# A change to a kernel

A Trainium2 kernel in raw Bass. Each change is traced through the code before it is run; then its result is given, and at the end why.

## The inputs

From the reference program:

~~~python
D_MODEL = 1024
BATCH = 1
SEQ = 256
DEPTH = 2
GDN_HEADS = 4
GDN_DK = 128
GDN_DV = 128
GDN_CHUNK = 64
CONV_K = 4
MLA_HEADS = 8
MLA_Q_LORA = 384
MLA_KV_LORA = 256
MLA_NOPE = 128
MLA_ROPE = 64
MLA_DV = 128
ROPE_THETA = 10000.0
Q_BLOCK = 128
LRU_WIDTH = 512
LRU_BLOCKS = 8
LRU_BW = LRU_WIDTH // LRU_BLOCKS
RG_C = 8.0
RMS_EPS = 1e-6
L2_EPS = 1e-6
GDN_WIDTH = GDN_HEADS * GDN_DV
MLA_WIDTH = MLA_HEADS * MLA_DV
MIX_WIDTH = GDN_WIDTH + MLA_WIDTH + LRU_WIDTH
MLA_QK = MLA_NOPE + MLA_ROPE
IN_SPLITS = (GDN_HEADS * GDN_DK, GDN_HEADS * GDN_DK, GDN_WIDTH, GDN_HEADS, GDN_HEADS, GDN_WIDTH,
             MLA_Q_LORA, MLA_KV_LORA, MLA_ROPE, MLA_WIDTH,
             LRU_WIDTH, LRU_WIDTH)
IN_WIDTH = sum(IN_SPLITS)
CHUNK = 64
N_MEM = 256
N_A_LAYERS = DEPTH // 2
N_B_LAYERS = DEPTH - N_A_LAYERS
MAIN_WIDTH = 3 * D_MODEL // 4
MEM_WIDTH = D_MODEL // 4
MIX_WIDTH_2 = MAIN_WIDTH + MEM_WIDTH
HG_HEAD_DIM = 128
HG_HEADS = MAIN_WIDTH // HG_HEAD_DIM
FOX_HEAD_DIM = 64
def setup_inputs(seed=0):
    out = dict(first_inputs(seed))
    for name, value in second_inputs(seed + 1).items():
        if name != "x":
            out[name + "_2"] = value
    return out
def setup_inputs(seed=0):
    import zlib
    import numpy as np
    out = dict(_drawn_inputs(seed))
    spreads = {}
    factors = {'norm_gain': 5.493,
     'gdn_out_norm': 8.0,
     'mla_q_norm': 8.0,
     'mla_kv_norm': 8.0,
     'lru_conv_b': 2.764,
     'lru_b_r': 8.0,
     'lru_b_i': 8.0,
     'final_norm': 4.451,
     'ffn1_norm_2': 4.717,
     'mix_norm_2': 3.845,
     'mem_norm_2': 8.0,
     'mem_q_gain_2': 8.0,
     'mem_k_gain_2': 8.0,
     'hgrn_o_gain_2': 5.598,
     'fox_q_gain_2': 22.896,
     'kv_norm_2': 8.0,
     'fox_f_bias_2': 5.795,
     'fox_k_gain_2': 8.0,
     'ffn2_norm_2': 5.61}
    for name, (base, spread) in spreads.items():
        noise = np.random.default_rng([zlib.crc32(name.encode()), seed]).standard_normal(out[name].shape)
        drawn = base * np.exp(spread * noise) if base else spread * noise
        out[name] = __import__('jax').numpy.asarray(drawn.astype(out[name].dtype))
    for name, factor in factors.items():
        out[name] = (out[name] * factor).astype(out[name].dtype)
    return out
~~~

## The kernel

This version passes the check below. Parts that the changes do not touch are left out, as marked.

~~~python
from contextlib import ExitStack
import numpy as np
# ... lines 3 to 8 stand in the diff
AX = mybir.AxisListType.X
P = 128
S = 256
NT = S // P
D = 1024
KD = D // P
DFF = 2816
# ... lines 16 to 19 left out
H_F = 12
# ... lines 21 to 23 left out
SLOT = 2048
RING = 4
OFF = dict(gq=0, gk=512, gv=1024, ab=1536, gz=1544, mq=2056, mkv=2440, mkr=2696, mz=2760, lx=3784, lz=4296)
CONST = {}
def constant_array():
    cols = []
    def put(name, a):
        a = np.asarray(a, np.float32).reshape(a.shape[0], -1)
        full = np.zeros((P, a.shape[1]), np.float32)
        full[: a.shape[0]] = a
        start = sum(c.shape[1] for c in cols)
        CONST[name] = (start, start + a.shape[1])
        cols.append(full)
# ... lines 37 to 53 left out
    put("rot", rot)
    inv = (np.float32(1.0) / (np.float32(10000.0) ** (np.arange(0, ROPE, 2, dtype=np.float32) / np.float32(ROPE)))).astype(np.float32)
    ang = (np.arange(S, dtype=np.float32)[:, None] * inv[None, :]).astype(np.float32)
# ... lines 57 to 66 stand in the diff
def vector_array(p):
    cols = []
    def put(name, a):
        VEC[name] = (sum(c.shape[1] for c in cols), a.shape[1])
        cols.append(np.ascontiguousarray(a, np.float32))
    def feat(v):
        return v.reshape(-1, P).T
    def rows(v):
# ... lines 75 to 104 left out
        for half in range(2):
# ... lines 106 to 159 left out
def weight_blocks(w):
# ... lines 161 to 163 left out
    for st in schedule():
# ... lines 165 to 167 left out
        elif kind == "proj":
            _, l, name, j = st
# ... lines 170 to 178 left out
        elif kind == "outp":
            src = (w["w_out"] if st[1][0] == "h" else w["w_out_2"])[int(st[1][1])]
            for b in range(st[2] // 2):
                out.append(((st, b), src[2 * b * P:(2 * b + 2) * P, :].rearrange("(k p) n -> p k n", p=P), (2, D)))
        elif kind == "ffn":
            l = int(st[1][2])
            n = st[1][:2].replace("f", "ffn")
            pairs = DFF // 256
            def down(j):
                src = w[f"{n}_w_down_2"][l][256 * j:256 * j + 256, :]
# ... lines 189 to 210 left out
        self.at = {}
        self.bank = {}
        self.freed = {}
class Steps:
    def __init__(self, eng, name, sems, new):
        self.eng, self.name, self.sems, self.new = eng, name, sems, new
        self.count, self.waited, self.sem = {}, {}, None
    def stage(self, label, st=None):
        self.sem = f"{self.name}_{label}"
    def wait_ge(self, name, value):
        if self.waited.get(name, 0) < value:
            self.eng.wait_ge(self.sems(name), value)
            self.waited[name] = value
    def mark(self, *keys, frees=None, used=None):
        n = self.count[self.sem] = self.count.get(self.sem, 0) + 1
        for key in keys + ((("used", used),) if used is not None else ()):
            assert key not in self.new.at or self.new.at[key][0] == self.sem, key
            self.new.at[key] = (self.sem, n)
        if frees is not None:
            self.new.freed.setdefault(frees, []).append((self.sem, n))
        return self.sems(self.sem), 1
    def last(self):
        return self.sem, self.count[self.sem]
def two_blocks(nc, w, out, old):
    new = Known()
# ... lines 236 to 241 stand in the diff
        def sems(name):
            if name not in sem_of:
                sem_of[name] = ctx.enter_context(nc.semaphore(name))
# ... lines 245 to 262 stand in the diff
            return const[0:rows, a:b]
        def V(name):
            a, n = VEC[name]
# ... lines 266 to 271 stand in the diff
            if at is None:
                at = top[0]
                top[0] += n
                assert top[0] <= ARENA, top[0]
            v = arena[:, at:at + n]
            names = "abcd"[:len(dims)]
            if len(dims) > 1:
                v = v.rearrange(f"p ({' '.join(names)}) -> p {' '.join(names)}", **dict(zip(names[1:], dims[1:])))
            return v
# ... lines 281 to 308 left out
        qg = view(4, P)
        sq = view(2, 2, S)
# ... lines 311 to 345 stand in the diff
            v = small[:, col[0]:col[0] + n]
            col[0] += n
# ... lines 348 to 369 left out
        zf = scol(2, 12)
        def wslot(key):
# ... lines 372 to 377 stand in the diff
            v = b[:, 0:n]
            if len(dims) > 1:
                names = "abcd"[:len(dims)]
                v = v.rearrange(f"p ({' '.join(names)}) -> p {' '.join(names)}", **dict(zip(names[1:], dims[1:])))
            return v
# ... lines 383 to 388 left out
        before = dict(zip(norms, [None] + norms))
# ... lines 390 to 392 left out
        def att_of(name):
            if name[0] == "m":
                return dict(pairs=4, pb=pbuf, pt=ptbuf, causal=True, scale=float(NOPE + ROPE) ** -0.5, v=vv, wide=True)
            if name[0] == "e":
                return dict(pairs=2, pb=pb2, pt=pt2, causal=False, scale=0.125, v=vm, wide=False)
            return dict(pairs=6, pb=pb2, pt=pt2, causal=True, scale=0.125, v=vf, wide=False)
        def kw(name, t):
            return (t + 1) * P if att_of(name)["causal"] else S
        PRODUCER = {"gq": 0, "gk": 4, "gv": 8, "lx": 12}
        GATES = {"gz": 0, "mz": 4, "lz": 12}
# ... lines 403 to 409 stand in the diff
            return qp[:, i, :] if i < 5 else None
        def mixed_keys(id):
            if id[0] == "h":
                l = int(id[1])
                return [("ma", l, n) for n in range(2)] + [("mb", f"m{l}", hp) for hp in range(4)] + [("mc", l)]
            l = int(id[1])
            if l == 0:
                return [("hom", n, g) for n in range(2) for g in range(2)] + [("mb", f"e{l}", hp) for hp in range(2)]
            return [("mb", "x", hp) for hp in range(6)] + [("mb", f"e{l}", hp) for hp in range(2)]
# ... lines 419 to 424 left out
        def _(sp_eng):
            sy = Steps(sp_eng, "sp", sems, new)
            sp_eng.dma_start(x[:, :, :], w["x"].rearrange("b (t p) d -> p (b t) d", p=P)).then_inc(sems("x_in"), 16)
            sp_eng.dma_start(const[:, :], w["const"]).then_inc(sems("const_in"), 16)
            sp_eng.dma_start(vec[:, :], w["vec"]).then_inc(sems("vec_in"), 16)
# ... lines 430 to 442 stand in the diff
            sy.wait_ge(*at(("outp_x", "f21")))
            sp_eng.dma_start(out.rearrange("b (t p) d -> p (b t) d", p=P), x[:, :, :]).then_inc(sems("out_written"), 16)
            sp_eng.wait_ge(sems("out_written"), 16)
        @block.tensor
        def _(eng):
            pe = Steps(eng, "pe", sems, new)
            use = [None] * 8
            age = list(range(8))
            clock = [8]
            def group(key, among=range(8)):
                b = min(among, key=lambda i: age[i])
# ... lines 454 to 482 stand in the diff
                if id == "n0":
                    eng.wait_ge(sems("const_in"), 16)
                pe.wait_ge(*at(("xs", id)))
                for g in range(KD // 2):
                    b = group(("nt", id, g))
                    for kk in range(2):
                        for t in range(NT):
                            ins = eng.transpose(b[:, kk * S + t * P:kk * S + t * P + P],
# ... lines 491 to 515 stand in the diff
                    for g in range(2):
                        ins = mm(b[:, g * S:g * S + S], wv[:, g, i * P:i * P + P], cq[:, 12 + i, :])
                    ins.then_inc(*pe.mark(("lru", l, i), **dict(used=st) if i == 3 else {}))
            def st_decay(st):
# ... lines 520 to 528 left out
                for t in range(2):
# ... lines 530 to 540 stand in the diff
                for p in range(4):
# ... lines 542 to 544 left out
                for n in range(2):
                    b = group(("vT", l, n))
                    pe.wait_ge(*at(("silu", l, 2)))
# ... lines 548 to 559 left out
            def st_gdn_a(st):
                _, l, n = st
# ... lines 562 to 576 left out
            def st_tri(st):
                _, l, n, s = st
# ... lines 579 to 593 left out
            def st_gdn_o(st):
                _, l, n = st
# ... lines 596 to 629 left out
                b = group(("on", l, n))
# ... lines 631 to 637 stand in the diff
                    for k in range(3):
                        ins = mm(b[:, f * S:f * S + S], wv[:, k, 192 * f:192 * f + 128], mqkv[:, k, :], k == 0, k == 2)
# ... lines 640 to 644 left out
                ins.then_inc(*pe.mark(("ur", l, hp), used=st))
            def st_rot(st):
                _, l, i = st
                pe.wait_ge(*at(("qr", l, i)))
                b = group(("rot", l, i))
# ... lines 650 to 656 stand in the diff
                    for g in range(2):
                        for k in range(2):
                            c = 256 * (2 * f + g)
                            ins = mm(b[:, g * S:g * S + S], wv[:, k, c:c + P], mqkv[:, 3 + k, :], k == 0, k == 1)
# ... lines 661 to 667 left out
            def st_att(st):
                _, name, hp = st
                a = att_of(name)
                def scores(t):
                    wd = kw(name, t)
                    tok = slice(t * P, t * P + P)
                    for f in range(2):
                        b = group(("sc", name, hp, t, f))
                        o = b[:, 0:wd]
                        half = slice(64 * f, 64 * f + 64)
# ... lines 678 to 714 left out
                for t in range(NT):
                    nk = kw(name, t) // P
                    pe.wait_ge(*at(("pts", name, hp, t)))
                    for f in range(2):
                        h = 2 * hp + f if a["wide"] else hp
                        for kt in range(nk):
                            ins = mm(b[:, f * S + t * P:f * S + t * P + P], a["v"][:, kt, h * P:h * P + P],
# ... lines 722 to 733 stand in the diff
                    group(("acc", st[1], j), among=[4 + j])
            def st_outp(st):
# ... lines 736 to 745 stand in the diff
                need_xT(id)
                open_acc(st)
                for j in range(pairs + 1):
# ... lines 749 to 764 stand in the diff
            def st_memq(st):
# ... lines 766 to 768 left out
                mm(b[:, :], C("ones64"), sq2[:, 1, :, :].rearrange("p a b -> p (a b)")).then_inc(*pe.mark(("mqn", l)))
            def st_px(st):
                id = dict(pa="mix0", pb="mix1", pk="kv")[st[0]]
# ... lines 772 to 782 stand in the diff
                    b = group(("kdT", g))
                    for h in range(n):
                        ins = eng.transpose(b[:, h * P:h * P + P], kd[:, a + h, :], ident)
                    ins.then_inc(*pe.mark(("kdT", g)))
                for g, (a, n) in enumerate(((0, 4), (4, 2))):
# ... lines 788 to 833 left out
            def st_fox_d(st):
# ... lines 835 to 842 left out
                for u in range(2):
# ... lines 844 to 855 stand in the diff
                       outp=st_outp, final=None, ffn=st_ffn, memkv=st_memkv, memq=st_memq, pa=st_px, pb=st_px, pk=st_px,
                       hg_f=None, hg_state=st_hg_state, hg_level=st_hg_level, hg_o=st_hg_o, fox_q=st_fox_norm,
                       fox_k=st_fox_norm, fox_d=st_fox_d)
            for st in sched:
                pe.stage(st[0], st)
                if PEX[st[0]]:
                    PEX[st[0]](st)
# ... lines 863 to 869 stand in the diff
                kw_ = dict(bias=small_lnq()) if extra else {}
                A(dst, dst, ACT.Exp, scale=-0.5, **kw_).then_inc(*ac.mark(*((key,) if key else ())))
                ac.wait_ge(*ac.last())
            def st_norm(st):
                id = st[1]
                if id == "n0":
# ... lines 876 to 882 stand in the diff
                if before[id]:
                    ac.wait_ge(*at(("nt", before[id], KD // 2 - 1)))
                if id == "mix0":
                    ac.wait_ge(*at(("lbm",)))
                    A(lb[:, 1, :], lb[:, 0, :], ACT.Exp).then_inc(*ac.mark(("lbe",)))
                    ac.wait_ge(*ac.last())
                for t in range(NT):
                    A(xs_of(st)[:, t, :], src_of(st)[:, t, :], ACT.Square, accum_out=ss[:, t:t + 1]).then_inc(*ac.mark())
                    ac.wait_ge(*ac.last())
# ... lines 892 to 901 stand in the diff
                if chain:
                    ac.wait_ge(*ac.last())
            def softplus_exp(tag):
                ac.wait_ge(*at((tag, "abs")))
                A(sp[:, 1, 0:spn[tag]], sp[:, 1, 0:spn[tag]], ACT.Exp, scale=-1.0).then_inc(*ac.mark((tag, "e")))
# ... lines 907 to 917 left out
            def st_proj(st):
                _, l, name, j = st
                n = blocks[block_no[st]][2][1]
                nf = max(1, n // P)
                src = ps(st, nf, S)
# ... lines 923 to 958 left out
            def st_decay(st):
# ... lines 960 to 963 left out
                src = v[:, 0:8].rearrange("p (a b) -> p a b", a=2)
# ... lines 965 to 1003 left out
            def st_gdn_a(st):
                _, l, n = st
                g = ("kT", l, n)
                copy(ktm[:, n], g, ps(g, 4, P), ("ktm", l, n))
            def st_tri(st):
                _, l, n, s = st
# ... lines 1010 to 1013 left out
            def st_gdn_o(st):
                _, l, n = st
# ... lines 1016 to 1018 left out
                    copy(St, ("S", l), ps(("S", l), 4, P), ("St", l))
# ... lines 1020 to 1026 left out
            def st_uq(st):
                _, l, hp = st
# ... lines 1029 to 1035 left out
            def st_ukv(st):
                _, l, j = st
# ... lines 1038 to 1044 left out
            def st_att(st):
                _, name, hp = st
                a = att_of(name)
                for t in range(NT):
                    wd = kw(name, t)
                    ac.wait_ge(*at(("max", name, hp, t)))
                    for f in range(2):
                        dst = a["pb"][:, t, f, 0:wd]
                        if name[0] == "e":
# ... lines 1054 to 1056 left out
                            src, fr = ps(g, wd), dict(frees=g)
                        else:
                            src, fr = dst, {}
# ... lines 1060 to 1066 left out
                    copy(a["pt"][:, t, 0:nk], g, ps(g, nk, 2, P), ("pts", name, hp, t))
            def st_ffn(st):
# ... lines 1069 to 1077 stand in the diff
                copy(vm, ("mv", l), ps(("mv", l), 2, 256), ("vm", str(l)))
                g = ("mkn", l)
                ac.wait_ge(*at(g))
                rsqrt(rn2[:, 0], ps(g, 2, S), 64, True, frees=g, key=("mkrn", l))
            def st_memq(st):
                l = st[1]
                g = ("mqn", l)
                ac.wait_ge(*at(g))
# ... lines 1086 to 1091 stand in the diff
                    ac.wait_ge(*at(st))
                    A(hE[:, two, :], v, ACT.Exp, scale=-1.0).then_inc(*ac.mark(frees=st))
                    ac.wait_ge(*ac.last())
                    A(hE[:, two, :], hE[:, two, :], ACT.Ln, bias=1.0).then_inc(*ac.mark())
                    ac.wait_ge(*ac.last())
                    A(hE[:, two, :], hE[:, two, :], ACT.Exp, scale=-1.0).then_inc(*ac.mark(("sig", j)))
# ... lines 1098 to 1110 left out
                    copy(vf[:, :, 256 * j:256 * j + 256], st, ps(st, 2, 256), ("vf", j))
# ... lines 1112 to 1131 left out
            def st_hg_o(st):
                n = st[1]
                for g, m in enumerate((4, 2)):
                    gk = ("ho", n, g)
                    dst = sq2[:, g, :, :].rearrange("p a b -> p (a b)")[:, 0:m * P]
# ... lines 1137 to 1160 left out
            X = dict(norm=st_norm, ab=st_ab, proj=st_proj, lru=st_lru, decay=st_decay, l2=st_l2, mla_norm=st_mla_norm,
                     gdn_a=st_gdn_a, tri=st_tri, gdn_o=st_gdn_o, uq=st_uq, rot=None, ukv=st_ukv, att=st_att,
                     outp=None, final=None, ffn=st_ffn, memkv=st_memkv, memq=st_memq, pa=st_px, pb=st_px, pk=st_px,
                     hg_f=st_hg_f, hg_state=st_hg_state, hg_level=st_hg_level, hg_o=st_hg_o, fox_q=st_fox_norm,
                     fox_k=st_fox_norm, fox_d=st_fox_d)
            for st in sched:
                ac.stage(st[0], st)
                if st[0] == "final":
                    ac.wait_ge(*at(("x_ready", "final")))
                    for t in range(NT):
                        A(xs2[:, t, :], x[:, t, :], ACT.Square, accum_out=ss[:, t:t + 1]).then_inc(*ac.mark())
                        ac.wait_ge(*ac.last())
                    rsqrt(rstd, ss, D, True, key=("rstd", "final"))
                elif X[st[0]]:
                    X[st[0]](st)
        @block.vector
# ... lines 1177 to 1182 stand in the diff
                dv.wait_ge(*dv.last())
                TTs(sp[:, 1, 0:n], sp[:, 0, 0:n], z, ALU.max).then_inc(*dv.mark((tag, "abs")))
                dv.wait_ge(*dv.last())
            def softplus_back(tag, z, dst, sign=1.0):
# ... lines 1187 to 1189 left out
                TS(q, e, 2.0, None, ALU.add).then_inc(*dv.mark())
# ... lines 1191 to 1211 left out
            def st_norm(st):
# ... lines 1213 to 1217 left out
                if id == "mix0":
# ... lines 1219 to 1226 left out
                    TTs(lb[:, 4, :], lb[:, 3, :], lb[:, 3, :], ALU.subtract).then_inc(*dv.mark())
                    dv.wait_ge(*dv.last())
                    TS(lb[:, 5, :], lb[:, 4, :], -1.0, 1.0, ALU.mult, ALU.add).then_inc(*dv.mark(("lb",)))
                    dv.wait_ge(*dv.last())
# ... lines 1231 to 1236 stand in the diff
                    TS(dst_of(st)[:, k, :], ps(g, 2, S)[:, k % 2, :], V(st[3])[:, k:k + 1], None, ALU.mult).then_inc(*dv.mark(("xT", id, k), frees=g))
            def st_ab(st):
# ... lines 1239 to 1243 left out
                TTs(z, v[:, :, 4:8], over(V(f"dt_bias{l}"), 2), ALU.add).then_inc(*dv.mark(frees=st))
# ... lines 1245 to 1276 left out
            def st_proj(st):
                _, l, name, j = st
# ... lines 1279 to 1399 left out
            def st_att(st):
# ... lines 1401 to 1448 left out
                else:
                    for f in range(2):
                        half = slice(64 * f, 64 * f + 64)
# ... lines 1452 to 1457 left out
            def add_acc(st, scale):
# ... lines 1459 to 1465 left out
                for nx in sched[i + 1:]:
# ... lines 1467 to 1469 left out
                    if nx[0] == "norm" and nx[2] == "x":
# ... lines 1471 to 1473 left out
                        new.at[("x_ready", "f11")] = new.at[("outp_x", st[1])]
                        break
            def st_outp(st):
                add_acc(st, 1.0)
            def st_ffn(st):
# ... lines 1479 to 1489 stand in the diff
                eng.wait_ge(sems("final_gain"), 16)
                for t in range(NT):
                    TS(x[:, t, :], x[:, t, :], rstd[:, t:t + 1], None, ALU.mult).then_inc(*dv.mark())
                    dv.wait_ge(*dv.last())
                    TTs(x[:, t, :], x[:, t, :], xT[:, 0:4, :].rearrange("p a b -> p (a b)"), ALU.mult).then_inc(*dv.mark(("final", t), ("x_ready", "f10")))
                    dv.wait_ge(*dv.last())
            def st_memkv(st):
                l = st[1]
                dv.wait_ge(*at(("mkrn", l)))
                for i in range(2):
                    STT(out=km[:, i, :], in0=km[:, i, :], scalar=V(f"mem_k_gain{l}")[:, 0:1], in1=rn2[:, 0, i, :],
                                op0=ALU.mult, op1=ALU.mult).then_inc(*dv.mark(("km", str(l))))
            def st_memq(st):
                l = st[1]
                dv.wait_ge(*at(("mqrn", l)))
                for i in range(2):
# ... lines 1506 to 1511 stand in the diff
                    dv.wait_ge(*dv.last())
                    zz = zf.rearrange("p a b -> p (a b)")
                    TS(zz, zz, -1.0, None, ALU.mult).then_inc(*dv.mark())
# ... lines 1515 to 1547 left out
            def st_hg_level(st):
# ... lines 1549 to 1551 left out
                nb = 6 * S // (2 * s)
# ... lines 1553 to 1563 left out
            def st_hg_o(st):
                n = st[1]
                for g, (a, m) in enumerate(((0, 4), (4, 2))):
# ... lines 1567 to 1574 left out
                    STT(out=mm_, in0=r, scalar=V("hgrn_o_gain")[:, 0:1], in1=mm_, op0=ALU.mult, op1=ALU.mult).then_inc(*dv.mark(("hom", n, g)))
            def st_fox_norm(st):
                z = st[0][-1]
                buf = qf if z == "q" else kf
                for p in range(3):
                    dv.wait_ge(*at((f"f{z}rn", p)))
                    for i in range(2):
                        b = buf[:, 2 * p + i, :]
                        STT(out=b, in0=b, scalar=V(f"fox_{z}_gain")[:, 0:1], in1=rn2[:, p % 2, i, :],
# ... lines 1584 to 1590 stand in the diff
                dv.stage(st[0], st)
# ... lines 1592 to 1594 left out
        def _(eng):
            po = Steps(eng, "pool", sems, new)
# ... lines 1597 to 1599 left out
            eng.memset(small[:, 511:512], float(-0.5 * np.log(128.0))).then_inc(*po.mark(("consts",)))
# ... lines 1601 to 1605 left out
            for st in sched:
# ... lines 1607 to 1628 left out
                elif kind == "gdn_a" :
                    _, l, n = st
                elif kind == "tri":
                    _, l, n, s = st
# ... lines 1633 to 1684 left out
    for _ in range(2):
# ... lines 1686 to 1692 left out
~~~

## The check

Each version is built for the chip and then run in the instruction-level simulator with its race detector on. The run must end, and the outputs must be finite and agree with the reference within bounds. A version can fail by a data race, a semaphore race, a deadlock, NaN or inf, wrong values, a read of memory that it has not written, or a refusal by the build. The simulator fills memory that was never written with NaN and refuses most reads of bytes that still belong to an earlier tile.

## Change 1, to the kernel above

~~~diff
--- before.py
+++ after.py
@@ -3,6 +3,7 @@
 import concourse.bass as bass
 from concourse import mybir
 F32 = mybir.dt.float32
+F32R = mybir.dt.float32r
 U32 = mybir.dt.uint32
 ALU = mybir.AluOpType
 ACT = mybir.ActivationFunctionType
@@ -57,10 +58,6 @@
     ang = np.concatenate([ang, ang], 1).T
     put("cos", np.concatenate([np.cos(ang)] * 2, 0))
     put("sin", np.concatenate([np.sin(ang)] * 2, 0))
-    sel = np.zeros((H_F, H_F, P))
-    for h in range(H_F):
-        sel[h, h] = 1.0
-    put("sel", sel.reshape(H_F, -1))
     put("restart", np.broadcast_to((t % P != 0) * 1.0, (P, S)))
     return np.concatenate(cols, 1)
 VEC = {}
@@ -236,6 +233,8 @@
     sched = schedule()
     blocks = weight_blocks(w)
     block_no = {key: i for i, (key, _, _) in enumerate(blocks)}
+    split = [key for key, _, _ in blocks if key[0] in ("pa", "pb", "pk") or key[0][0] == "ffn"]
+    split_no = {key: i for i, key in enumerate(split)}
     ctx = ExitStack()
     with ctx:
         sem_of = {}
@@ -245,18 +244,19 @@
             return sem_of[name]
         def at(key):
             return old.at[key] if old.at else ("counting", 1)
-        def sb(name, shape):
-            return ctx.enter_context(nc.sbuf_tensor(name, shape, F32))
+        def sb(name, shape, dtype=F32):
+            return ctx.enter_context(nc.sbuf_tensor(name, shape, dtype))
         ncon = w["const"].shape[1]
         nvec = w["vec"].shape[1]
         const = sb("const", [P, ncon])
         vec = sb("vec", [P, nvec])
         x = sb("x", [P, NT, D])
-        xT = sb("xT", [P, KD, S])
         ring = sb("ring", [P, RING, SLOT])
         small = sb("small", [P, 512])
         ARENA = 35120
-        arena = sb("arena", [P, ARENA])
+        first_half = ExitStack()
+        xT = first_half.enter_context(nc.sbuf_tensor("xT", [P, KD, S], F32))
+        arena = first_half.enter_context(nc.sbuf_tensor("arena", [P, ARENA], F32))
         PB = [ctx.enter_context(nc.psum_tensor(f"bank{i}", [P, 512], F32)) for i in range(8)]
         def C(name, rows=P):
             a, b = CONST[name]
@@ -266,6 +266,8 @@
             return vec[:, a:a + n]
         ident = C("ident")
         ones = C("ones")
+        def pick(h, n):
+            return ident[0:n, h:h + 1].to_broadcast([n, P])
         top = [0]
         def view(*dims, at=None):
             n = int(np.prod(dims))
@@ -311,35 +313,40 @@
         rn = view(2, 2, S)
         rows = view(2, S)
         hybrid_top = top[0]
+        first_half.close()
+        xh, xl = (sb(n, [P, KD, S], F32R) for n in ("xT_high", "xT_rest"))
+        wh, wl = (sb(n, [P, 2, SLOT], F32R) for n in ("weights_high", "weights_rest"))
+        hh, hl = (sb(n, [P, 2, 2, S], F32R) for n in ("hidden_high", "hidden_rest"))
+        ARENA = 22784
+        arena = sb("arena2", [P, ARENA])
         top[0] = 0
         xs2 = view(NT, D)
-        hT = view(2, 2, S)
+        pb2 = view(2, 2, S, at=0)
+        pt2 = view(2, 2, 2, P, at=4 * S)
+        sq2 = view(2, 2, S)
+        rn2 = view(2, 2, S)
         sg = view(2, 2, S)
-        mem = view(NT, D)
-        memT = view(KD, S)
         km = view(2, S)
         qm = view(2, S)
         vm = view(NT, 256)
         mix2 = view(8, S)
-        kf = view(6, S)
-        vf = view(NT, 768)
-        Drow = view(1, S)
         qf = view(6, S)
-        pb2 = view(2, 2, S)
-        pt2 = view(2, 2, 2, P)
-        sq2 = view(2, 2, S)
-        rn2 = view(2, 2, S)
         nDb = view(H_F, S, at=top[0])
         hc = view(6, S)
         hk = view(6, S)
+        kf = view(6, S, at=top[0])
+        vf = view(NT, 768, at=top[0] + 6 * S)
         hE = view(6, S)
         hX = view(6, S)
+        mem = view(NT, D, at=top[0])
         ST = view(12, P)
         hv = view(NT, 768)
+        memT = view(KD, S, at=top[0])
         qe = view(6, P)
         kd = view(6, P)
         kdT = view(6, P)
         hS = view(6, P)
+        Drow = view(1, S)
         col = [0]
         def scol(*dims):
             n = int(np.prod(dims))
@@ -372,6 +379,9 @@
             i = block_no[key]
             k, n = blocks[i][2]
             return ring[:, i % RING, 0:k * n].rearrange("p (k n) -> p k n", k=k)
+        def split_slot(key, part):
+            k, n = blocks[block_no[key]][2]
+            return part[:, split_no[key] % 2, 0:k * n].rearrange("p (k n) -> p k n", k=k)
         def ps(group, *dims):
             b = PB[old.bank.get(group, 0)]
             n = int(np.prod(dims))
@@ -403,7 +413,7 @@
         def src_of(st):
             return x if st[2] == "x" else mem
         def dst_of(st):
-            return xT if st[2] == "x" else memT
+            return memT if st[2] == "mem" else xT if st[1] in ("n0", "n1") else None
         def xs_of(st):
             return xs if st[1] in ("n0", "n1") else xs2
         def l_sq(i):
@@ -430,13 +440,21 @@
             mem_at = block_no[(("ffn", "f10"), "g", 4)]
             for i, (key, src, (k, n)) in enumerate(blocks):
                 if i >= RING:
-                    sy.wait_ge(*at(("used", blocks[i - RING][0])))
+                    was = blocks[i - RING][0]
+                    if was in split_no:
+                        sy.wait_ge(*at(("rest", was)))
+                    else:
+                        sy.wait_ge(*at(("used", was)))
                 dst = ring[:, i % RING, 0:k * n].rearrange("p (k n) -> p k n", k=k)
                 sp_eng.dma_start(dst, src).then_inc(sems(f"landed{i % RING}"), 16)
                 if key == (("outp", "h1", 16), 6):
                     sy.wait_ge(*at(("used", ("proj", 1, "mz", 3))))
                     sp_eng.dma_start(xT[:, 0:4, :].rearrange("p a b -> p (a b)"),
                                      w["final_norm"].unsqueeze(0).to_broadcast([P, D])).then_inc(sems("final_gain"), 16)
+                if key == (("ffn", "f11"), "g", 4):
+                    sy.wait_ge(*at(("ho", 1, 1)))
+                    sy.wait_ge(*at(("hom", 1, 1)))
+                    sp_eng.dma_start(mem[:, :, :], w["mem"].rearrange("b (t p) d -> p (b t) d", p=P)).then_inc(sems("mem_in"), 16)
                 if i == mem_at:
                     sy.wait_ge(*at(("final", 0)))
                     sp_eng.dma_start(mem[:, :, :], w["mem"].rearrange("b (t p) d -> p (b t) d", p=P)).then_inc(sems("mem_in"), 16)
@@ -454,29 +472,41 @@
                 age[b] = clock[0]
                 clock[0] += 1
                 if use[b] is not None:
-                    for at in old.freed.get(use[b], []):
-                        pe.wait_ge(*at)
+                    for read in old.freed.get(use[b], []):
+                        pe.wait_ge(*read)
                     assert not old.at or use[b] in old.freed, use[b]
                 use[b] = key
                 new.bank[key] = b
                 return PB[b]
             def landed(key):
                 i = block_no[key]
+                if key in split_no:
+                    pe.wait_ge(*at(("high", key)))
+                    pe.wait_ge(*at(("rest", key)))
+                    return [split_slot(key, wh), split_slot(key, wl)]
                 eng.wait_ge(sems(f"landed{i % RING}"), 16 * (i // RING + 1))
-                return wslot(key)
+                return [wslot(key)]
+            def products(wv, src):
+                return [(wv[0], src[0])] if len(wv) == 1 else [(wv[0], src[0]), (wv[0], src[1]), (wv[1], src[0])]
             def mm(o, a, b, first=True, last=True):
                 return eng.matmul(o, a, b, start=first, stop=last)
             def feature_major(key, gkey, wv, tiles, K, src, among=range(8)):
                 b = group(gkey, among)
+                terms = products(wv, src)
                 for f, (c0, m) in enumerate(tiles):
                     for k in range(K):
-                        ins = mm(b[0:m, f * S:f * S + S], wv[:, k, c0:c0 + m], src[:, k, :], k == 0, k == K - 1)
+                        for i, (a, z) in enumerate(terms):
+                            ins = mm(b[0:m, f * S:f * S + S], a[:, k, c0:c0 + m], z[:, k, :],
+                                     k == 0 and i == 0, k == K - 1 and i == len(terms) - 1)
                 ins.then_inc(*pe.mark(gkey, used=key))
             def token_major(key, gkey, wv, n, K, src):
                 b = group(gkey)
+                terms = products(wv, src)
                 for t in range(NT):
                     for k in range(K):
-                        ins = mm(b[:, t * n:t * n + n], src[:, k, t * P:t * P + P], wv[:, k, 0:n], k == 0, k == K - 1)
+                        for i, (a, z) in enumerate(terms):
+                            ins = mm(b[:, t * n:t * n + n], z[:, k, t * P:t * P + P], a[:, k, 0:n],
+                                     k == 0 and i == 0, k == K - 1 and i == len(terms) - 1)
                 ins.then_inc(*pe.mark(gkey, used=key))
             def st_norm(st):
                 id = st[1]
@@ -491,25 +521,29 @@
                                                 xs_of(st)[:, t, (2 * g + kk) * P:(2 * g + kk + 1) * P], ident)
                     ins.then_inc(*pe.mark(("nt", id, g)))
             def need_xT(id):
+                if id[0] != "n" and id[:2] != "mm":
+                    pe.wait_ge(*at(("xl", id)))
+                    return
                 for k in range(KD):
                     pe.wait_ge(*at(("xT", id, k)))
             def st_ab(st):
                 need_xT(f"n{st[1]}")
-                token_major(st, st, landed(st), 8, KD, xT)
+                token_major(st, st, landed(st), 8, KD, [xT])
             def st_proj(st):
                 wv = landed(st)
                 n = blocks[block_no[st]][2][1]
                 if st[2] == "mkr":
+                    wv = wv[0]
                     b = group(st)
                     for half in range(2):
                         for k in range(KD):
                             ins = mm(b[64 * half:64 * half + 64, 0:S], wv[:, k, 0:64], xT[:, k, :], k == 0, k == KD - 1)
                     ins.then_inc(*pe.mark(st, used=st))
                 else:
-                    feature_major(st, st, wv, [(c, P) for c in range(0, n, P)], KD, xT)
+                    feature_major(st, st, wv, [(c, P) for c in range(0, n, P)], KD, [xT])
             def st_lru(st):
                 l = st[1]
-                wv = landed(st)
+                wv = landed(st)[0]
                 for i in range(4):
                     pe.wait_ge(*at(("conv", l, 12 + i)))
                     b = group(("lru", l, i))
@@ -530,11 +564,10 @@
                     ins = mm(b[0:4, t * P:t * P + P], beta[:, t, :], ident)
                 ins.then_inc(*pe.mark(("brow", l)))
                 pe.wait_ge(*at(("rows", l)))
-                sel = C("sel")
                 for h in range(H_G):
                     b = group(("gb", l, h))
-                    mm(b[:, 0:S], sel[0:4, h * P:h * P + P], rows[0:4, 0, :])
-                    ins = mm(b[:, S:2 * S], sel[0:4, h * P:h * P + P], rows[0:4, 1, :])
+                    mm(b[:, 0:S], pick(h, 4), rows[0:4, 0, :])
+                    ins = mm(b[:, S:2 * S], pick(h, 4), rows[0:4, 1, :])
                     ins.then_inc(*pe.mark(("gb", l, h)))
             def st_l2(st):
                 l = st[1]
@@ -631,7 +664,7 @@
                 mm(b[:, :], ones, sq[:, n, :, :].rearrange("p a b -> p (a b)")).then_inc(*pe.mark(("on", l, n)))
             def st_uq(st):
                 _, l, hp = st
-                wv = landed(st)
+                wv = landed(st)[0]
                 pe.wait_ge(*at(("mlan", l)))
                 b = group(("uq", l, hp))
                 for f in range(2):
@@ -650,7 +683,7 @@
                 mm(b[:, 0:S], C("rot"), qr[:, i, :]).then_inc(*pe.mark(("rot", l, i)))
             def st_ukv(st):
                 _, l, j = st
-                wv = landed(st)
+                wv = landed(st)[0]
                 pe.wait_ge(*at(("mlan", l)))
                 for f in range(2):
                     b = group(("kn", l, j, f))
@@ -722,12 +755,13 @@
                                      a["pt"][:, t, kt, f, :], kt == 0, kt == nk - 1)
                 ins.then_inc(*pe.mark(("pv", name, hp)))
             def accumulate(st, K, src, bkey, first, last):
-                wv = landed(bkey)
+                terms = products(landed(bkey), src)
                 for k in range(2):
-                    for t in range(NT):
-                        for half in range(2):
-                            ins = mm(PB[4 + 2 * t + half][:, :], src(k, t), wv[:, k, 512 * half:512 * half + 512],
-                                     first and k == 0, last and k == 1)
+                    for i, (a, z) in enumerate(terms):
+                        for t in range(NT):
+                            for half in range(2):
+                                ins = mm(PB[4 + 2 * t + half][:, :], z(k, t), a[:, k, 512 * half:512 * half + 512],
+                                         first and k == 0 and i == 0, last and k == 1 and i == len(terms) - 1)
                 ins.then_inc(*pe.mark(*((("acc", st[1]),) if last else ()), used=bkey))
             def open_acc(st):
                 for j in range(4):
@@ -736,10 +770,10 @@
                 open_acc(st)
                 src = mixed if st[1][0] == "h" else mix2
                 nb = st[2] // 2
-                for k in mixed_keys(st[1]):
-                    pe.wait_ge(*at(k))
+                for key in mixed_keys(st[1]):
+                    pe.wait_ge(*at(key))
                 for b in range(nb):
-                    accumulate(st, 2, lambda k, t: src[:, 2 * b + k, t * P:t * P + P], (st, b), b == 0, b == nb - 1)
+                    accumulate(st, 2, [lambda k, t: src[:, 2 * b + k, t * P:t * P + P]], (st, b), b == 0, b == nb - 1)
             def st_ffn(st):
                 id = st[1]
                 pairs = DFF // 256
@@ -749,16 +783,16 @@
                     if j < pairs:
                         for z in "gu":
                             wv = landed((st, z, j))
-                            feature_major((st, z, j), (id, z, j), wv, [(0, P), (P, P)], KD, xT, among=range(4))
+                            feature_major((st, z, j), (id, z, j), wv, [(0, P), (P, P)], KD, [xh, xl], among=range(4))
                     if j:
                         i = j - 1
                         pe.wait_ge(*at((id, "h", i)))
-                        accumulate(st, 2, lambda k, t: hT[:, i % 2, k, t * P:t * P + P], (st, "d", i), i == 0, i == pairs - 1)
+                        accumulate(st, 2, [lambda k, t, v=v: v[:, i % 2, k, t * P:t * P + P] for v in (hh, hl)], (st, "d", i), i == 0, i == pairs - 1)
             def st_memkv(st):
                 l = st[1]
                 need_xT(f"mm{l}")
-                feature_major((st, 0), ("mk", l), landed((st, 0)), [(0, P), (P, P)], KD, memT)
-                token_major((st, 1), ("mv", l), landed((st, 1)), 256, KD, memT)
+                feature_major((st, 0), ("mk", l), landed((st, 0)), [(0, P), (P, P)], KD, [memT])
+                token_major((st, 1), ("mv", l), landed((st, 1)), 256, KD, [memT])
                 pe.wait_ge(*at(("mksq", l)))
                 b = group(("mkn", l))
                 mm(b[:, :], C("ones64"), sq2[:, 0, :, :].rearrange("p a b -> p (a b)")).then_inc(*pe.mark(("mkn", l)))
@@ -772,11 +806,11 @@
                 need_xT(id)
                 wv = landed(st)
                 if st[1] in ("i", "v"):
-                    token_major(st, st, wv, 256, KD, xT)
+                    token_major(st, st, wv, 256, KD, [xh, xl])
                 elif st[1] == "f" and st[0] == "pk":
-                    token_major(st, st, wv, 12, KD, xT)
+                    token_major(st, st, wv, 12, KD, [xh, xl])
                 else:
-                    feature_major(st, st, wv, [(0, P), (P, P)], KD, xT)
+                    feature_major(st, st, wv, [(0, P), (P, P)], KD, [xh, xl])
             def st_hg_state(st):
                 pe.wait_ge(*at(("kd",)))
                 for g, (a, n) in enumerate(((0, 4), (4, 2))):
@@ -844,12 +878,11 @@
                     ins = mm(b[0:12, 0:S], lf[:, u, :], tri[:, u, :], u == 0, u == 1)
                 ins.then_inc(*pe.mark(("fDr",)))
                 pe.wait_ge(*at(("Drow",)))
-                sel = C("sel")
                 for i in range(6):
                     b = group(("fDb", i))
                     for f in range(2):
                         h = 2 * i + f
-                        ins = mm(b[:, f * S:f * S + S], sel[0:12, h * P:h * P + P], Drow[0:12, 0, :])
+                        ins = mm(b[:, f * S:f * S + S], pick(h, 12), Drow[0:12, 0, :])
                     ins.then_inc(*pe.mark(("fDb", i)))
             PEX = dict(norm=st_norm, ab=st_ab, proj=st_proj, lru=st_lru, decay=st_decay, l2=st_l2, mla_norm=st_mla_norm,
                        gdn_a=st_gdn_a, tri=st_tri, gdn_o=st_gdn_o, uq=st_uq, rot=st_rot, ukv=st_ukv, att=st_att,
@@ -863,7 +896,33 @@
         @block.scalar
         def _(eng):
             ac = Steps(eng, "act", sems, new)
-            A = eng.activation
+            tables = [None]
+            SET = {ACT.Exp: "exp_ln", ACT.Ln: "exp_ln", ACT.Silu: "silu", ACT.Sigmoid: "sigmoid"}
+            def A(dst, src, func, **kw_):
+                need = SET.get(func, tables[0])
+                if func == ACT.Tanh and tables[0] == "exp_ln":
+                    need = "exp"
+                if need != tables[0] and need == "exp_ln":
+                    eng.preload_act_table_set("natural_log_exp_and_others")
+                tables[0] = need
+                return eng.activation(dst, src, func, **kw_)
+            splits = [0]
+            def split_until(n):
+                while splits[0] < min(n, len(split)):
+                    i = splits[0]
+                    splits[0] += 1
+                    key = split[i]
+                    b = block_no[key]
+                    if i == 0:
+                        ac.wait_ge(*at(("final", 1)))
+                    if i >= 2:
+                        ac.wait_ge(*at(("used", split[i - 2])))
+                    eng.wait_ge(sems(f"landed{b % RING}"), 16 * (b // RING + 1))
+                    k, c = blocks[b][2]
+                    half = k * c // 2
+                    for z in range(2):
+                        part = slice(z * half, z * half + half)
+                        A(wh[:, i % 2, part], ring[:, b % RING, part], ACT.Copy).then_inc(*ac.mark(("high_piece", key, z), ("high", key)))
             def rsqrt(dst, src, n, eps, frees=None, extra=0.0, key=None):
                 A(dst, src, ACT.Ln, bias=small_eps(), scale=1.0 / n).then_inc(*ac.mark(frees=frees))
                 ac.wait_ge(*ac.last())
@@ -876,7 +935,7 @@
                     eng.wait_ge(sems("x_in"), 16)
                     ac.wait_ge(*at(("consts",)))
                 elif st[2] == "mem":
-                    eng.wait_ge(sems("mem_in"), 16)
+                    eng.wait_ge(sems("mem_in"), 16 * (int(id[2]) + 1))
                     ac.wait_ge(*at(("outp_x", f"f1{id[2]}")))
                 else:
                     ac.wait_ge(*at(("x_ready", id)))
@@ -892,10 +951,16 @@
                 rsqrt(rstd, ss, D, True, key=("rstd", id))
                 if id == "n0":
                     eng.wait_ge(sems("vec_in"), 16)
+                if dst_of(st) is None:
+                    split_until(splits[0] + 2)
                 for k in (0, 1, 4, 5):
                     g = ("nt", id, k // 2)
                     ac.wait_ge(*at(g))
-                    A(dst_of(st)[:, k, :], ps(g, 2, S)[:, k % 2, :], ACT.Copy, scale=V(st[3])[:, k:k + 1]).then_inc(*ac.mark(("xT", id, k), frees=g))
+                    src, gain = ps(g, 2, S)[:, k % 2, :], V(st[3])[:, k:k + 1]
+                    if dst_of(st) is None:
+                        A(xh[:, k, :], src, ACT.Copy, scale=gain).then_inc(*ac.mark(("xh", id, k)))
+                    else:
+                        A(dst_of(st)[:, k, :], src, ACT.Copy, scale=gain).then_inc(*ac.mark(("xT", id, k), frees=g))
             def copy(dst, group, src, *keys, func=ACT.Copy, chain=False, **kw_):
                 ac.wait_ge(*at(group))
                 A(dst, src, func, **kw_).then_inc(*ac.mark(*keys, frees=group))
@@ -1069,9 +1134,11 @@
                 id = st[1]
                 for j in range(DFF // 256):
                     g = (id, "g", j)
+                    split_until(split_no[(st, "g", j)] + (3 if j else 2))
                     if j >= 2:
                         ac.wait_ge(*at((id, "h", j - 2)))
                     copy(sg[:, j % 2], g, ps(g, 2, S), (id, "s", j), func=ACT.Silu)
+                split_until(split_no[(st, "d", DFF // 256 - 1)] + 1)
             def st_memkv(st):
                 l = st[1]
                 copy(km, ("mk", l), ps(("mk", l), 2, S), ("kmr", l))
@@ -1086,6 +1153,7 @@
                 rsqrt(rn2[:, 1], ps(g, 2, S), 64, True, frees=g, key=("mqrn", l))
             def st_px(st):
                 kind, z, j = st
+                split_until(split_no[st] + 2)
                 two = slice(2 * j, 2 * j + 2)
                 v = ps(st, 2, S)
                 if kind == "pa" and z == "f":
@@ -1177,6 +1245,20 @@
         def _(eng):
             dv = Steps(eng, "dve", sems, new)
             TTs, TS, STT = eng.tensor_tensor, eng.tensor_scalar, eng.scalar_tensor_tensor
+            splits = [0]
+            def split_until(n):
+                while splits[0] < min(n, len(split)):
+                    i = splits[0]
+                    splits[0] += 1
+                    key = split[i]
+                    b = block_no[key]
+                    k, c = blocks[b][2]
+                    half = k * c // 2
+                    for z in range(2):
+                        part = slice(z * half, z * half + half)
+                        dv.wait_ge(*at(("high_piece", key, z)))
+                        TTs(wl[:, i % 2, part], ring[:, b % RING, part], wh[:, i % 2, part].bitcast(F32),
+                            ALU.subtract).then_inc(*dv.mark(("rest", key)))
             def softplus_front(tag, z):
                 n = spn[tag]
                 TS(sp[:, 0, 0:n], z, -1.0, None, ALU.mult).then_inc(*dv.mark())
@@ -1231,6 +1313,21 @@
                 dv.wait_ge(*at(("rstd", id)))
                 for t in range(NT):
                     TS(xs_of(st)[:, t, :], src_of(st)[:, t, :], rstd[:, t:t + 1], None, ALU.mult).then_inc(*dv.mark(("xs", id)))
+                if dst_of(st) is None:
+                    split_until(splits[0] + 2)
+                    for k in (2, 3, 0, 1, 6, 7, 4, 5):
+                        g = ("nt", id, k // 2)
+                        src, gain = ps(g, 2, S)[:, k % 2, :], V(st[3])[:, k:k + 1]
+                        if k in (2, 3, 6, 7):
+                            dv.wait_ge(*at(g))
+                            TS(xh[:, k, :], src, gain, None, ALU.mult).then_inc(*dv.mark())
+                            dv.wait_ge(*dv.last())
+                        else:
+                            dv.wait_ge(*at(("xh", id, k)))
+                            dv.wait_ge(*at(("xh", id, k | 1)))
+                        STT(out=xl[:, k, :], in0=src, scalar=gain, in1=xh[:, k, :].bitcast(F32), op0=ALU.mult,
+                            op1=ALU.subtract).then_inc(*dv.mark(("xl", id), frees=g))
+                    return
                 for k in (2, 3, 6, 7):
                     g = ("nt", id, k // 2)
                     dv.wait_ge(*at(g))
@@ -1479,11 +1576,18 @@
                 id = st[1]
                 for j in range(DFF // 256):
                     g = (id, "u", j)
+                    split_until(split_no[(st, "g", j)] + (3 if j else 2))
                     dv.wait_ge(*at(g))
                     dv.wait_ge(*at((id, "s", j)))
+                    h = sg[:, j % 2]
+                    TTs(h, ps(g, 2, S), h, ALU.mult).then_inc(*dv.mark((id, "h32", j), frees=g))
+                    dv.wait_ge(*dv.last())
                     if j >= 2:
                         dv.wait_ge(*at(("used", (st, "d", j - 2))))
-                    TTs(hT[:, j % 2], ps(g, 2, S), sg[:, j % 2], ALU.mult).then_inc(*dv.mark((id, "h", j), frees=g))
+                    eng.tensor_copy(hh[:, j % 2], h).then_inc(*dv.mark())
+                    dv.wait_ge(*dv.last())
+                    TTs(hl[:, j % 2], h, hh[:, j % 2].bitcast(F32), ALU.subtract).then_inc(*dv.mark((id, "h", j)))
+                split_until(split_no[(st, "d", DFF // 256 - 1)] + 1)
                 add_acc(st, 0.5)
             def st_final(st):
                 dv.wait_ge(*at(("rstd", "final")))
@@ -1506,6 +1610,7 @@
                     STT(out=qm[:, i, :], in0=qm[:, i, :], scalar=V(f"mem_q_gain{l}")[:, 0:1], in1=rn2[:, 1, i, :],
                                 op0=ALU.mult, op1=ALU.mult).then_inc(*dv.mark(("qm", str(l))))
             def st_px(st):
+                split_until(split_no[st] + 2)
                 if st[0] == "pk" and st[1] == "f":
                     dv.wait_ge(*at(st))
                     TTs(zf, ps(st, 2, 12), over(V("fox_f_bias"), 2), ALU.add).then_inc(*dv.mark(frees=st))
@@ -1584,7 +1689,7 @@
                                     op0=ALU.mult, op1=ALU.mult).then_inc(*dv.mark((f"{z}f", p)))
             X = dict(norm=st_norm, ab=st_ab, proj=st_proj, lru=st_lru, decay=st_decay, l2=st_l2, mla_norm=st_mla_norm,
                      gdn_a=st_gdn_a, tri=st_tri, gdn_o=st_gdn_o, uq=None, rot=st_rot, ukv=None, att=st_att,
-                     outp=st_outp, final=st_final, ffn=st_ffn, memkv=st_memkv, memq=st_memq, pa=None, pb=None, pk=st_px,
+                     outp=st_outp, final=st_final, ffn=st_ffn, memkv=st_memkv, memq=st_memq, pa=st_px, pb=st_px, pk=st_px,
                      hg_f=st_hg_f, hg_state=st_hg_state, hg_level=st_hg_level, hg_o=st_hg_o, fox_q=st_fox_norm,
                      fox_k=st_fox_norm, fox_d=st_fox_d)
             for st in sched:
~~~

### Trace

1. The diff, in order.
 - Constants: `F32R` is added and the `sel` columns go. `pick` broadcasts a column of `ident`.
 - `split`/`split_no` list the pa, pb, pk and ffn blocks.
 - SBUF: `xT` and `arena` close early. `xh, xl, wh, wl, hh, hl` and `arena2` follow, with new aliases (`pb2/pt2` on `xs2`, `kf/vf` on `hE/hX`, `mem` on `ST/hv`, `memT` on `qe/kd/kdT`).
 - SP: a ring slot of a split block is freed by `("rest", was)`, and `mem` is loaded a second time.
 - PE: two or three products per operand pair, with waits on `high`, `rest` and `xl`.
 - ACT: a table chooser, `split_until` writing `wh`, and `xh` in the norm.
 - DVE: `split_until` writing `wl`, `xl`, the `hh/hl` split, and `pa`/`pb` now run `st_px`.

2. `pick(h, n)`: element (k, m) is `ident[k, h]`, 1 only for k == h. `sel[h, h] = 1.0` gave the same matrix, so the values are equal. The operand starts at partition 0 and has a free step of 0 along the partition, which keeps the partitions in dim 0. Closed.

3. Space, in floats per partition. Before: 2048 + 35120 = 37168. After: 2048·2 + 4096·2 + 1024·2 = 14336, plus 22784, gives 37120. The second layout is 48 floats smaller, and `const` has lost 12·128 = 1536 columns. Inside `arena2`: `xs2` 0–2048 (`pb2` to 1024, `pt2` to 2048), `sq2` to 3072, `rn2` to 4096, `sg` to 5120, `km` 5632, `qm` 6144, `vm` 6656, `mix2` 8704, `qf` 10240, `hc/hk` 13312, `hE/hX` 16384, `ST` 17920, `hv` 19456, `qe` 20224, `kd` 20992, `kdT` 21760, `hS` 22528, `Drow` 22784. That equals `ARENA`, so the assertion holds.

4. Does `xh` overwrite the final gain held in `xT`? `xh` takes the place of `xT`. DVE reads the gain in `st_final` and marks `("x_ready", "f10")` for both t. ACT's first `xh` write waits for `("nt", "f10", 0)`, which follows DVE's later `("xs", id)`. ACT's `wh` writes wait for `("final", 1)`. Closed.

5. Does the second `mem` load hit live `ST/hv`? It waits for `("ho", 1, 1)` and `("hom", 1, 1)`, after the last printed product and its normalisation. The readers of `ST` stand in omitted lines. The norm waits for `16 * (int(id[2]) + 1)`: 16 for mm0, 32 for mm1, which matches two loads. `kf` and `vf` end at 16384, where `mem` begins. No fault shown.

6. Splits within an ffn. With PE's order g0, u0, g1, u1, d0, g2, u2, d1, …, the local split indices are g0=0, u0=1, g_j=3j−1, u_j=3j, d_{j−1}=3j+1, d10=32.
 - j=0: limit 2, nothing beyond the norm's two splits.
 - j=1: limit 5, splitting g1, u1, d0. They wait for `used` of g0, u0, g1, none of which needs silu 1.
 - j=5: g5, u5, d4 wait for `used` of u4, d3, g5. d3 needs h3, already made; g5 needs g3's bank, freed by silu 3.
 - After the loop: d10 waits for `used` of u10.
 The ffn asks for nothing past its own last block. Closed for the ffn, provided it starts with at most two splits ahead.

7. Splits within the px stages. ACT and DVE begin `st_px` with `split_until(split_no[st] + 2)`. For px index s the loop runs i up to s+1, one block past the current one. The norm has done s0 and s0+1. At px s0 nothing is added; at s0+1 it adds s0+2, waiting for `used` of s0, which PE can reach. Middle trips are sound.

8. The last px of the mixer. Take the last `pa` block at split index s. The call splits s+1, which lies in a later stage; `min(n, len(split))` clips only at the end of the whole list. What must land before s+1 can be read? ACT executes `eng.wait_ge(sems(f"landed{b % RING}"), 16 * (b // RING + 1))` for its block b.

9. Which blocks lie between? `outp` is not in `split`, and each outp of the second half has `st[2] // 2` blocks. `mixed_keys` gives layer 1 six `x` pairs and two `e` pairs, 8 tiles (`MIX_WIDTH_2` = 1024), so 4 blocks of 256 rows. `pb` is mix1, and its outp must come before the ffn `f21` that ends the program. So after the last `pb` block the next split block is f21's g0, at block b, with outp blocks b−4 to b−1 in between.

10. SP's side: for i = b it executes `was = blocks[b - RING][0]` with `RING = 4`, and `was` is outp block 0, so it waits for `("used", (outp, 0))`. PE marks that only after `for key in mixed_keys(st[1]): pe.wait_ge(*at(key))`, including `("mb", "x", hp)` and `("mb", "e1", hp)`. Those keys need ACT's work in `st_att`, such as the `("pts", …)` copies PE waits for, and the last px's own evacuation, which stands after `split_until`.

11. Could ACT have done that work already? Whatever the last px feeds is consumed only after `split_until` returns on ACT and DVE. DVE's `("rest", …)` for the same block waits for ACT's `high_piece`, so DVE halts too. The cycle: ACT waits for landed b, SP waits for used outp 0, PE waits for mixed keys, and these wait for ACT and DVE. No schedule breaks it. If mix0 is laid out likewise (`hom` four keys for six tiles plus two `e`, again 1024 rows), the same cycle closes earlier, before f20's g0.

12. A second instance at `pk`. After its last px, `splits[0]` is s+2, with s+1 already the next ffn's g0 if that ffn follows directly. That norm then runs `split_until(splits[0] + 2)`, taking u0 and g1. g1 waits for `("used", g0)`. PE's g0 needs `("xl", id)`, and ACT writes its `xh` pieces only after this call. That too would be a cycle. The omitted schedule decides whether that ffn follows directly, but step 11 does not depend on it.

13. Remaining places. `hh` waits for `used` of d(j−2) before reuse, and `hl` follows it in the same trip. `wl[i % 2]` is protected by ACT's wait for `split[i - 2]` through `high_piece`. The three products open with start only at k == 0 and i == 0, one group per column range, and drop only the rest-by-rest term.

14. Weighing: the layout, aliases and products show no fault in the printed lines. The one-block look-ahead across outp needs a ring slot that only outp can free, on every schedule. The forecast is a deadlock, at the end of the first mixer projection stage whose next split block lies behind four outp blocks.

Verdict before the run: it deadlocks (chance of passing: 4 in 100).

### Result

The version deadlocked.

~~~text
DeadlockException: Deadlock detected!
simulate(): machine quiescent with 16 timeline(s) still parked — deadlock:
  core 0 I-11268: parked on SemWait { wait: SyncWait { sync_type: semaphore, id: 103, ant_name: Some("landed0"), wait_mode: sem_ge_imm, wait_value: Some(512), wait_reg: None }, receive_overhead_ns: 8 }
  core 0 I-13739: parked on SemWait { wait: SyncWait { sync_type: semaphore, id: 166, ant_name: Some("act_pa"), wait_mode: sem_ge_imm, wait_value: Some(41), wait_reg: None }, receive_overhead_ns: 7 }
[cut]
~~~

## Trying a fix

Steps 8 to 11 found this, at mix0. `landed0` at 512 is block 124, ACT's wait at the last `pa`; DVE likely waits for that block's `high_piece`, `act_pa` at 41. The message is cut. Capping both look-aheads at the kind's last block also mends `pb` and step 12's `pk`.

~~~diff
--- before.py
+++ after.py
@@ -236,4 +236,5 @@
     split = [key for key, _, _ in blocks if key[0] in ("pa", "pb", "pk") or key[0][0] == "ffn"]
     split_no = {key: i for i, key in enumerate(split)}
+    split_end = {key[0]: i + 1 for i, key in enumerate(split)}
     ctx = ExitStack()
     with ctx:
@@ -1154,5 +1155,5 @@
             def st_px(st):
                 kind, z, j = st
-                split_until(split_no[st] + 2)
+                split_until(min(split_no[st] + 2, split_end[st[0]]))
                 two = slice(2 * j, 2 * j + 2)
                 v = ps(st, 2, S)
@@ -1611,5 +1612,5 @@
                                 op0=ALU.mult, op1=ALU.mult).then_inc(*dv.mark(("qm", str(l))))
             def st_px(st):
-                split_until(split_no[st] + 2)
+                split_until(min(split_no[st] + 2, split_end[st[0]]))
                 if st[0] == "pk" and st[1] == "f":
                     dv.wait_ge(*at(st))
~~~

The last `pa`, `pb` or `pk` now splits nothing beyond itself. The next norm splits exactly two blocks, after `x_ready` on ACT, so every outp block has been used by then. Both engines keep the same split order and parity. The risk is what the deadlock hid: the aliases of `mem`, `memT`, `kf` and `pb2`, whose readers partly stand in left-out lines, and the accuracy of the split products. These look ordered, so a pass is likelier than not. Chance of passing: 76 in 100.

The patched version passed the check.

The pass confirms that capping the look-ahead in `st_px` removes the deadlock; the patched version was not run on a chip. It cures the fault. No run tested the `pb` or `pk` cap alone, and "ACT's wait at the last `pa`" is a guess at the left-out schedule. The patch gives up the early split of the next stage's first block, even where that block follows directly in the ring. No other place to mend shows.

## Why change 1 failed

The rule comes from the code's waits: an in-order engine must not wait for a ring block whose slot is freed only by work that needs instructions queued behind that wait. Before the change PE alone waited for `landed`, in block order, and its `used` freed the slots. The Trainium skill's page on debugging hangs names an unsatisfiable set of semaphore waits as a cause of hangs, so a chip would hang too (not run).

The trace in hindsight. The trace's forecast was right, by the true cause. Steps 8 to 11 decided it; `act_pa` in the message points to mix0, the earlier case that step 11 named after working through mix1.

Step 1 is false in "two or three products": `products` returns one pair or three.

Steps 9 and 11 rested on the left-out schedule for outp directly preceding the ffn; the result supports that order without printing it. Step 12's second cycle was conditional on that schedule and was never reached. The patched version does not have it: after the last `pk` its norm splits two blocks, g0 and u0, so g1 is not asked for before `xl`. The pass also leaves no checker objection to the layout and aliases of steps 3 to 5.

To carry over. When an in-order engine begins prefetching from a shared ring by a filtered index, check for each block it waits for that the work which frees the ring slot and the destination buffer needs nothing queued behind the prefetch. Blocks that the filter skips, like the four of outp here, can break this.
